# A change to a kernel

A Trainium2 kernel in raw Bass. Each change is traced through the code before it is run; then its result is given, and at the end why.

## The inputs

From the reference program:

~~~python
D_MODEL = 1024
BATCH = 1
SEQ = 256
DEPTH = 2
N_MIXERS = 2
EPS = 1e-6
BLOCK = 128
RET_HEADS = D_MODEL // 256
RET_DK = 256
RET_DV = 2 * RET_DK
RET_QK = RET_HEADS * RET_DK
RET_V = RET_HEADS * RET_DV
RET_IN = 2 * RET_QK + 2 * RET_V
ROPE_BASE = 10000.0
SB_HEADS = D_MODEL // 64
SB_DH = 64
SB_IN = 3 * SB_HEADS * SB_DH
D_FF = 2816
CONV_W = 3
DEPTH_2 = 1
D_MIX = D_MODEL
D_MLSTM = D_MIX // 2
D_MOBA = D_MIX - D_MLSTM
MLSTM_HEADS = 4
MLSTM_HEAD_DIM = D_MLSTM // MLSTM_HEADS
MLSTM_CHUNK = 64
CONV_WIDTH = 4
MOBA_HEADS = 8
MOBA_HEAD_DIM = D_MOBA // MOBA_HEADS
MOBA_BLOCK = 256
MOBA_TOPK = 3
MOBA_Q_CHUNK = 32
N_GROUPS = 4
EXPERTS_PER_GROUP = 8
N_EXPERTS = N_GROUPS * EXPERTS_PER_GROUP
EXPERT_TOPK = 2
D_EXPERT = 512
MOE_ROW_BLOCK = 256
IN_COLS = 4 * D_MLSTM + 2 * MLSTM_HEADS + 3 * D_MOBA
_drawn_inputs = setup_inputs
def setup_inputs(seed=0):
    out = dict(first_inputs(seed))
    for name, value in second_inputs(seed + 1).items():
        if name != "x":
            out[name + "_2"] = value
    return out
def setup_inputs(seed=0):
    import zlib
    import numpy as np
    out = dict(_drawn_inputs(seed))
    spreads = {}
    factors = {'sb_norm': 3.939,
     'b_ada_2': 3.206,
     'g_norm1_2': 8.0,
     'b_conv_2': 128.002,
     'g_mlstm_head_2': 8.0,
     'g_norm2_2': 4.693,
     'b_router_group_2': 64.0,
     'b_router_expert_2': 8.0,
     'g_final_2': 20.82}
    for name, (base, spread) in spreads.items():
        noise = np.random.default_rng([zlib.crc32(name.encode()), seed]).standard_normal(out[name].shape)
        drawn = base * np.exp(spread * noise) if base else spread * noise
        out[name] = __import__('jax').numpy.asarray(drawn.astype(out[name].dtype))
    for name, factor in factors.items():
        out[name] = (out[name] * factor).astype(out[name].dtype)
    return out
~~~

## The kernel

This version passes the check below. Parts that the changes do not touch are left out, as marked.

~~~python
from contextlib import ExitStack
import numpy as np
import concourse.bass as bass
from concourse import mybir
P = 128
D = 1024
T = 256
NT = T // P
KD = D // P
C = 512
EPS = 1e-6
RH, RDK, RDV = 4, 256, 512
RV = RH * RDV
SH, SDH = 16, 64
FF = 2816
FP = FF // P
LH, LDH = 4, 128
MH, MDH = 8, 64
# ... lines 19 to 24 left out
TRI = 3 * P
# ... lines 26 to 28 left out
I32 = mybir.dt.int32
U32 = mybir.dt.uint32
ALU = mybir.AluOpType
ACT = mybir.ActivationFunctionType
# ... lines 33 to 39 stand in the diff
NCONST = _at
NKEPT = CONST["iota"][1]
SMALL = {}
_at = 0
for _name, _n in (("ret_norm", KD), ("sb_norm", KD), ("ffn_norm", 2 * KD), ("g1", KD), ("g2", KD), ("c", KD),
# ... lines 45 to 48 left out
NSMALL = _at
def shape_constants():
    i = np.arange(P)
    s, t = i[:, None], i[None, :]
    out = np.zeros((P, NCONST), np.float32)
    def put(name, value):
        a, b = CONST[name]
# ... lines 56 to 62 stand in the diff
    decay = np.zeros((P, RH, TRI))
    for h in range(RH):
        log_g = np.log(1.0 - 2.0 ** (-5.0 - h))
        diag = np.where(s <= t, np.exp((t - s) * log_g), 0.0)
        decay[:, h] = np.concatenate([diag, np.exp((t - s + P) * log_g), diag], 1) * RDK ** -0.5
# ... lines 68 to 74 left out
def rows(w):
    return w.rearrange("(k p) n -> p k n", p=P)
def weight_plan(A):
    units = []
    def wide(phase, slot, w, c0):
        units.append((phase, slot, [((0, KD), (0, C), rows(w)[:, :, c0:c0 + C])]))
# ... lines 81 to 91 left out
    for u in range(4):
        wide("ret_qk", u % 2, A["ret_w_in"][0], u * C)
    for u in range(8):
        wide("ret_vg", u % 2, A["ret_w_in"][0], (4 + u) * C)
    for u, s in enumerate((2, 0, 1, 2)):
# ... lines 97 to 106 stand in the diff
    ffn_down(1, (2, 0, 1, 2, 0, 1))
    gates = 4 * LH * LDH
    for c0, s in zip((0, C, gates + 8, gates + 8 + C, 2 * C, 3 * C, gates + 8 + 2 * C), (2, 0, 1, 2, 0, 1, 2)):
        wide("mix_in", s, A["w_in_2"][0], c0)
# ... lines 111 to 113 left out
class Link:
    def __init__(self, eng, sem):
        self.eng, self.sem, self.n, self.off = eng, sem, 0, None
    def __call__(self, ins):
        ins.then_inc(self.sem, 1)
        self.n += 1
        self.eng.wait_ge(self.sem, self.n if self.off is None else self.off + self.n)
    def enter(self, i, per):
        self.start, self.per, self.off = self.n, per, i * per
    def leave(self, trips):
        assert self.n - self.start == self.per, (self.n - self.start, self.per)
        self.n, self.off = self.start + trips * self.per, None
def build(nc, A, out):
    units = weight_plan(A)
# ... lines 128 to 130 left out
    halves, count, n_halves = {}, {}, 0
    for phase, ns in phases.items():
        tail = units[ns[-1]][2][0][1]
        halves[phase], count[phase] = n_halves, 2 * len(ns) - (1 if tail == 2 else 0)
        n_halves += count[phase]
    PROJECTIONS = ("ret_out", "down0", "sb_out", "down1", "mix_out")
    holder, before = [None] * 6, []
# ... lines 138 to 140 left out
    with ExitStack() as ctx:
        def sb(name, shape, dt=F32):
            return ctx.enter_context(nc.sbuf_tensor(name, shape, dt))
        names = set()
        def sem(name):
            assert name not in names
            names.add(name)
            return ctx.enter_context(nc.semaphore(name))
        ring = [sb(f"ring{s}", [P, KD * C]) for s in range(3)]
        x = sb("x", [P, NT, D])
        xn = sb("xn", [P, NT, D])
        hT = sb("hT", [P, KD, T])
        const = sb("const", [P, NKEPT])
        small = sb("small", [P, NSMALL])
        stat = sb("stat", [P, 64])
        credit = sb("credit", [P, 8])
# ... lines 157 to 162 left out
        with ExitStack() as moved:
            moved.enter_context(nc.sbuf_tensor("pad0", [P, 1152], F32))
            selT = moved.enter_context(nc.sbuf_tensor("selection_turned", [P, T], F32R))
# ... lines 166 to 171 stand in the diff
            hTl = split.enter_context(nc.sbuf_tensor("h_low", [P, KD, T], F32R))
            w_hi = [split.enter_context(nc.sbuf_tensor(f"w_high{i}", [P, KD, T], F32R)) for i in range(2)]
            w_lo = [split.enter_context(nc.sbuf_tensor(f"w_low{i}", [P, KD, T], F32R)) for i in range(2)]
        ring += [sb(f"ring{s}", [P, KD * C]) for s in range(3, 6)]
        wide = [r[:, :].rearrange("p (k n) -> p k n", k=KD) for r in ring]
        tall = [r[:, :].rearrange("p (k n) -> p k n", k=4) for r in ring]
        def carve(start, *dims):
            n = int(np.prod(dims))
            assert start + n <= ARENA, (start, dims)
            v = arena[:, start:start + n]
            if len(dims) == 2:
                v = v.rearrange("p (a b) -> p a b", a=dims[0])
            if len(dims) == 3:
                v = v.rearrange("p (a b c) -> p a b c", a=dims[0], b=dims[1])
            return v
        ps = ctx.enter_context(nc.psum_tensor("ps", [P, 8, C], F32))
        def k_(name):
            a, b = CONST[name]
            return const[:, a:b] if b <= NKEPT else arena[:, ARENA - NCONST + a:ARENA - NCONST + b]
# ... lines 191 to 197 stand in the diff
        tables_in = sem("tables_in")
        x_in, ident_in, const_in, small_in, row_in = [sem("x_in0"), sem("x_in1")], sem("ident_in"), sem("const_in"), sem("small_in"), sem("row_in")
        out_done, first_in, out_ready = sem("out_done"), sem("first_in"), sem("out_ready")
        x_new = sem("x_new")
        dve_chain, act_chain, over_chain = sem("dve_chain"), sem("act_chain"), sem("over_chain")
        norm_ss, norm_ms, norm_sd, norm_xn = sem("norm_ss"), sem("norm_ms"), sem("norm_sd"), sem("norm_xn")
        norm_tr, norm_ha, norm_hv = sem("norm_tr"), sem("norm_ha"), sem("norm_hv")
        norm_hi, norm_lo = sem("norm_high"), sem("norm_low")
        hi_done, lo_done, wide_mm = sem("hi_done"), sem("lo_done"), sem("wide_mm")
        src_hi, src_lo, tile0_mm = sem("src_high"), sem("src_low"), sem("tile0_mm")
# ... lines 208 to 302 left out
        def tiles_normed(pe, r, k):
            pe.wait_ge(norm_lo, 4 * N_TR[r] + k // 2 + 1)
# ... lines 305 to 330 left out
        def split_high(act, phase, h, i=None, per=0):
            n, m = phases[phase][h // 2], halves[phase] + h
            slot, off = units[n][1], (0 if i is None else i * (per // 4 * 16 * len(units[n][2])))
            if phase == "ret_qk" and h == 0:
                act.wait_ge(first_in, 16)
            else:
                act.wait_ge(ring_in[slot], off + arrivals(n))
            if m >= 2:
                act.wait_ge(wide_mm, (m - 1) if i is None else i * per + (m - 1))
            for raw, (hi,) in pieces(phase, slot, h, (w_hi[m % 2],)):
                nc.scalar.activation(hi, raw, ACT.Copy).then_inc(hi_done, 1)
        def split_low(dve, phase, h, i=None, per=0, eng=nc.vector):
            n, m = phases[phase][h // 2], halves[phase] + h
            slot = units[n][1]
            for c, (raw, (hi, lo)) in enumerate(pieces(phase, slot, h, (w_hi[m % 2], w_lo[m % 2]))):
                dve.wait_ge(hi_done, (2 * m + c + 1) if i is None else i * (2 * per) + (2 * m + c + 1))
                last = eng.tensor_tensor(lo, raw, hi.bitcast(F32), ALU.subtract)
            last.then_inc(lo_done, 1)
        def src_count(phase, h):
            return sum(count[p] for p in PROJECTIONS[:PROJECTIONS.index(phase)]) + h
        def src_high(act, phase, src, h, ready):
            act.wait_ge(*ready(h))
            ks = slice(2 * (h % 4), 2 * (h % 4) + 2)
            nc.scalar.activation(hTh[:, ks, :], src[:, 2 * h:2 * h + 2, :], ACT.Copy).then_inc(src_hi, 1)
        def src_low(dve, phase, src, h):
            dve.wait_ge(src_hi, src_count(phase, h) + 1)
            ks = slice(2 * (h % 4), 2 * (h % 4) + 2)
            nc.vector.tensor_tensor(hTl[:, ks, :], src[:, 2 * h:2 * h + 2, :], hTh[:, ks, :].bitcast(F32),
                                    ALU.subtract).then_inc(src_lo, 1)
        def project_act(act, phase, src, ready, done=0, between=None):
            n = count[phase]
            wide_done(act, halves[phase])
            for h in range(done, min(4, n)):
                src_high(act, phase, src, h, ready)
            for h in range(n):
                if h + 2 < n:
                    wide_done(act, halves[phase] + h + 1)
                    split_high(act, phase, h + 2)
                if h + 4 < n:
                    src_high(act, phase, src, h + 4, ready)
                if between is not None:
                    between(h)
        def project_dve(dve, phase, src, between=None, done=0):
            n = count[phase]
            for h in range(done, min(4, n)):
                src_low(dve, phase, src, h)
            for h in range(n):
                if h + 2 < n:
                    split_low(dve, phase, h + 2)
                if h + 4 < n:
                    src_low(dve, phase, src, h + 4)
                if between is not None:
                    between(h)
        def wide_done(eng, n, i=None, per=0):
            eng.wait_ge(wide_mm, n if i is None else i * per + n)
        def split_ready(pe, phase, h, i=None, per=0):
# ... lines 387 to 394 stand in the diff
                        tiles_normed(nc.tensor, r, k)
                    hi, lo = w_hi[buf][:, k, f * P:(f + 1) * P], w_lo[buf][:, k, f * P:(f + 1) * P]
                    nc.tensor.matmul(o, hi, hTh[:, k, :], start=(k == 0), stop=False)
# ... lines 398 to 413 stand in the diff
            for h in range(n):
                if between is not None:
                    between(h)
                buf = split_ready(pe, phase, h)
                pe.wait_ge(src_lo, src_count(phase, h) + 1)
                w = [b[:, :, :].rearrange("p k n -> p (k n)") for b in (w_hi[buf], w_lo[buf])]
                for t in range(NT):
                    for kc in range(2):
                        first, end = (h == 0 and kc == 0), (h == n - 1 and kc == 1)
                        hi, lo = (s[:, 2 * (h % 4) + kc, t * P:(t + 1) * P] for s in (hTh, hTl))
                        for a, b, c in ((hi, 0, 0), (hi, 1, 1), (lo, 0, 2)):
                            for half in range(2):
                                cols = slice(kc * D + half * C, kc * D + (half + 1) * C)
                                last = nc.tensor.matmul(ps[:, 4 + 2 * t + half, :], a, w[b][:, cols],
                                                        start=(first and c == 0), stop=(end and c == 2))
                    if h == n - 1 and t == 0:
                        last.then_inc(tile0_mm, 1)
                last.then_inc(wide_mm, 1)
# ... lines 432 to 460 left out
        r_s, r_d, r_o, r_sq, r_ms, r_sd, r_y, r_t, r_ta, r_tv = (
            sem("r_" + n) for n in ("scores", "decayed", "o", "squares", "means", "roots", "y", "turned",
# ... lines 463 to 466 left out
        ada_acc = carve(8704, 12 * C)
# ... lines 468 to 470 left out
        up_id, up_cv, up_free, up_si, up_h = (
            sem("up_" + n) for n in ("identity", "convolved", "free", "silu", "h"))
        ada_in = [sem("ada_in0"), sem("ada_in1")]
        perm_in = sem("perm_in")
# ... lines 475 to 496 stand in the diff
        om = carve(5128, NT, C)
        va = carve(6152, NT, C)
        hm = carve(7176, NT, C)
        mixT = xn[:, :, :].rearrange("p a (b t) -> p (a b) t", t=T)
# ... lines 501 to 577 left out
        def _(sp):
# ... lines 579 to 614 left out
            def last_downs(r):
                N = TILES * (r + 1) - 2
# ... lines 617 to 621 left out
                for e in range(2):
                    dst, src, done = expert_tile(N + e)
                    sp.dma_start(dst[:, 2:4, :], src[:, 2:4, :]).then_inc(done, 16)
            for N in range(NS):
# ... lines 626 to 632 left out
                dst, src, done = expert_tile(N)
# ... lines 634 to 653 left out
        def _(pool):
# ... lines 655 to 666 left out
            def ada_load(nb, kh):
                pool.dma_start(ada_w[kh], w_ada[:, 4 * kh:4 * kh + 4, bass.ds(nb * C, C)]).then_inc(ada_in[kh], 16)
            pool.wait_ge(wide_mm, 2)
# ... lines 670 to 672 left out
            with pool.Fori(1, NB) as nb:
                for kh in range(2):
                    pool.wait_ge(ada_used, nb * 2 + (kh - 1))
                    ada_load(nb, kh)
            pool.wait_ge(ada_used, 2 * NB)
            pool.wait_ge(ada_ms, 2)
            for m in range(4):
                pool.dma_start(modr[:, m * KD:(m + 1) * KD],
                               msum[32 * m:32 * m + 1, :].rearrange("a (p k) -> a p k", p=P)).then_inc(mods_in, 16)
# ... lines 682 to 701 stand in the diff
            pool.dma_start(bg[0:LH, 0:1], A["b_gates_2"][0:1, 0:LH].rearrange("a h -> h a")).then_inc(mix_small, 16)
            pool.dma_start(bg[0:LH, 1:2], A["b_gates_2"][0:1, LH:2 * LH].rearrange("a h -> h a")).then_inc(mix_small, 16)
            pool.dma_start(ghead, A["g_mlstm_head_2"][0:1, :].broadcast_to([P, C])).then_inc(mix_small, 16)
            pool.dma_start(sel4[0:LH, :, :].rearrange("p a b -> p (a b)"), A["sel4"]).then_inc(mix_small, 16)
# ... lines 706 to 708 left out
            pool.wait_ge(lo_done, halves["mix_out"])
# ... lines 710 to 712 left out
            pool.dma_start(wr[:, :, 0:NG], A["w_router_group_2"][0].rearrange("(p k) n -> p k n", p=P)).then_inc(r_in, 16)
            pool.dma_start(wr[:, :, NG:], A["w_router_expert_2"][0].rearrange("(p k) n -> p k n", p=P)).then_inc(r_in, 16)
# ... lines 715 to 717 left out
        def _(pe):
            pe.wait_ge(ident_in, 16)
            norm_pe(pe, 0)
            with pe.Fori(0, 2) as i:
                for h in range(4):
                    buf = split_ready(pe, "ret_qk", h, i, 4)
                    pe.wait_ge(rqk_free, i * 4 + (h + 1))
                    by_feature(h, buf, None if h else 0).then_inc(wide_mm, 1)
            with pe.Fori(0, 4) as i:
                for b in range(2):
                    pe.wait_ge(rvg_fa, i * 2 + (b + 1))
                    pe.wait_ge(rvg_fv, i * 2 + (b + 1))
                    for c in range(2):
                        buf = split_ready(pe, "ret_vg", 2 * b + c, i, 4)
# ... lines 732 to 782 left out
            def ffn(l):
                with pe.Fori(0, 5) as i:
                    for h in range(4):
                        buf = split_ready(pe, f"up{l}", h, i, 4)
                        pe.wait_ge(up_free, i * 4 + ((FP + 4) * l + h + 1))
                        by_feature(h, buf, None if h else 2 * l + 1).then_inc(wide_mm, 1)
                        if l == 0:
                            pe.wait_ge(ada_in[h % 2], i * 32 + (16 * (h // 2) + 16))
                            if h % 2 == 0:
                                pe.wait_ge(ada_ev, i * 2 + (h // 2 + 1))
                            ada_part(4 + h // 2, h % 2)
                for h in (20, 21):
                    buf = split_ready(pe, f"up{l}", h)
                    pe.wait_ge(up_free, (FP + 4) * l + h + 1)
                    by_feature(h % 4, buf).then_inc(wide_mm, 1)
                    if l == 0:
                        pe.wait_ge(ada_in[h % 2], 16 * (NB - 1))
                        if h % 2 == 0:
                            pe.wait_ge(ada_ev, NB - 1)
                        ada_part(4, h % 2)
                def last_ada(h):
                    if h == 0:
                        pe.wait_ge(ada_ev, 2 + NB - 1)
                        pe.wait_ge(up_free, 4 + 20)
                        for half in range(2):
                            for m, q in enumerate((0, 1, 3, 4)):
                                last = nc.tensor.matmul(ps[32 * m:32 * (m + 1), 2 + half, :], ones[:, 0:32],
                                                        ada_acc[:, q * D + half * C:q * D + (half + 1) * C],
                                                        start=True, stop=True)
# ... lines 812 to 821 left out
            pe.wait_ge(const_in, 16)
            ffn(0)
            pe.wait_ge(ada_ev, 2 + NB)
            pe.wait_ge(x_new, update(1))
            for g, q in enumerate((2, 5)):
                for half in range(2):
                    last = nc.tensor.matmul(ps[:, 4 + 2 * g + half, :], ones,
                                            ada_acc[:, q * D + half * C:q * D + (half + 1) * C],
# ... lines 830 to 898 stand in the diff
            normed_whole(pe, 5)
            pe.wait_ge(mix_small, 80)
            for g in range(2):
# ... lines 902 to 906 left out
            for h in range(MIX):
                buf = split_ready(pe, "mix_in", h)
# ... lines 909 to 1115 left out
        def _(act):
# ... lines 1117 to 1156 left out
            for h in range(RH):
                ret_squares(h)
                if h >= 1:
                    ret_copy(h - 1)
                if h < 2:
                    split_high(act, "ret_out", h)
            ret_copy(RH - 1)
            project_act(act, "ret_out", yT, yT_ready)
            def ffn(l):
                def pair(b, j, off, split):
                    n = off + (2 * b + j)
                    w0, b0 = SMALL["conv_w"][0], SMALL["conv_b"][0]
                    act.wait_ge(wide_mm, off + (halves[f"up{l}"] + 2 * b + j + 1))
                    if split is not None:
                        split_high(act, f"up{l}", 2 * b + j + 2, split, 8)
                    elif b < 2:
                        split_high(act, f"up{l}", off + 2 * b + j + 2)
                    else:
                        if j == 1:
                            src_high(act, f"down{l}", hff, 0, hff_ready(l))
                        split_high(act, f"down{l}", j)
                        if j == 1:
                            src_high(act, f"down{l}", hff, 1, hff_ready(l))
                    for gv in range(2):
                        at = (l * 2 + gv) * FP
                        last = nc.scalar.activation(
                            cv[:, j, gv * T:(gv + 1) * T], ps[:, (2 * b + j) % 4, gv * T:(gv + 1) * T], ACT.Identity,
                            scale=small[:, bass.ds(n * 3 + (w0 + at * 3 + 2), 1)],
                            bias=small[:, bass.ds(n + (b0 + at), 1)])
                    last.then_inc(up_id, 1)
                    act.wait_ge(up_cv, off + (FP * l + 2 * b + j + 1))
                    nc.scalar.activation(cv[:, j, 0:T], cv[:, j, 0:T], ACT.Silu).then_inc(up_si, 1)
                    if l == 0 and j == 1:
                        act.wait_ge(ada_used, off + (2 * b + 2))
                        nc.scalar.activation(ada_acc[:, bass.ds(off * (C // 2) + b * C, C)], ps[:, 4 + b % 2, :], ACT.Copy)\
                            .then_inc(ada_ev, 1)
                if l == 0:
                    nc.scalar.activation(credit[:, 5:6], small[:, 0:1], ACT.Copy).then_inc(ada_ev, 2)
                with act.Fori(0, 2) as i:
                    nc.scalar.activation(credit[:, 7:8], small[:, 0:1], ACT.Silu)
                    for b in range(4):
                        for j in range(2):
# ... lines 1199 to 1202 left out
                def ada_rest(h):
                    if h == 1:
# ... lines 1205 to 1208 left out
                        nc.scalar.activation(msum[64:128, :].rearrange("p (h n) -> p h n", h=2), ps[64:128, 2:4, :],
                                             ACT.Copy).then_inc(ada_ms, 1)
                    if h == 6:
                        act.wait_ge(ada_used, 2 * NB)
                        nc.scalar.activation(ada_acc[:, (NB - 1) * C:NB * C], ps[:, 0, :], ACT.Copy).then_inc(ada_ev, 1)
                project_act(act, f"down{l}", hff, hff_ready(l), 2, None if l else ada_rest)
            split_high(act, "up0", 0)
            norm_act(act, 1)
# ... lines 1217 to 1264 stand in the diff
            split_high(act, "up1", 1)
            ffn(1)
            split_high(act, "mix_in", 0)
# ... lines 1268 to 1274 left out
            nc.scalar.activation(rows4[0:LH, 2, :], rows4[0:LH, 2, :], ACT.Ln, bias=1.0).then_inc(l_ln, 1)
            w0, b0 = SMALL["conv2_w"][0], SMALL["conv2_b"][0]
            for q in range(4):
# ... lines 1278 to 1281 left out
                for f in range(2):
                    n = 2 * q + f
                    last = nc.scalar.activation(cvm[:, f, :], ps[:, q, f * T:(f + 1) * T], ACT.Identity,
                                                scale=small[:, w0 + 4 * n + 3:w0 + 4 * n + 4],
                                                bias=small[:, b0 + n:b0 + n + 1])
# ... lines 1287 to 1315 left out
            for h in range(MH):
                act.wait_ge(b_mx, h + 1)
                for blk, (c0, c1) in enumerate(((0, P), (P, TRI))):
                    last = nc.scalar.activation(m_sc[h % 3][:, c0:c1], m_sc[h % 3][:, c0:c1], ACT.Exp,
                                                bias=mst[:, 4 * h + blk:4 * h + blk + 1],
# ... lines 1321 to 1393 left out
        def _(dve):
# ... lines 1395 to 1468 left out
            def ffn(l):
                base = (FP + 4) * l
                def pair(b, j, off, split):
# ... lines 1472 to 1500 left out
                    dve.wait_ge(up_free, off + (base + 4 + 2 * b + j + 1))
                    dve.wait_ge(up_si, off + (FP * l + 2 * b + j + 1))
# ... lines 1503 to 1507 left out
                            pair(b, j, i * 8, i)
                link.leave(2)
                for b in range(3):
# ... lines 1511 to 1517 stand in the diff
                mr = modr[:, :].rearrange("p (m k) -> p m k", m=4)
                dve.wait_ge(mods_in, 64)
                ba = b_ada.rearrange("p (m k) -> p m k", m=6)
                dve.wait_ge(perm_in, 16 * (2 + KD))
                for m, row in enumerate((ba[:, 0, :], ba[:, 1, :], perm[:, 0, :], perm[:, 1, :])):
                    last = nc.vector.tensor_tensor(mr[:, m, :], mr[:, m, :], row, ALU.add)
                link(last)
                for n, (sh, scl, g) in enumerate(((0, 1, s_("g1")), (2, 3, perm[:, 2, :]))):
                    nc.vector.tensor_copy(mods[:, 2 * n + 1, :], mr[:, sh, :])
# ... lines 1527 to 1584 stand in the diff
            norm_dve(dve, link, 3)
            nc.vector.memset(credit[:, 0:1], 0.0).then_inc(up_free, 4)
            split_norm(dve, 3, 1)
            split_low(dve, "up1", 1)
# ... lines 1589 to 1600 left out
            row = lambda n: rows4[0:LH, n, :]
# ... lines 1602 to 1928 left out
    A = {n[3:-5]: nc.dram_tensor(n, a.shape, mybir.dt.from_np(a.dtype), kind="ExternalInput").ap()
         for n, a in arrays.items()}
# ... lines 1931 to 1934 left out
~~~

## The check

Each version is built for the chip and then run in the instruction-level simulator with its race detector on. The run must end, and the outputs must be finite and agree with the reference within bounds. A version can fail by a data race, a semaphore race, a deadlock, NaN or inf, wrong values, a read of memory that it has not written, or a refusal by the build. The simulator fills memory that was never written with NaN and refuses most reads of bytes that still belong to an earlier tile.

## Change 1, to the kernel above

~~~diff
--- before.py
+++ after.py
@@ -33,7 +33,7 @@
 AX = mybir.AxisListType.X
 CONST = {}
 _at = 0
-for _name, _n in (("ident", P), ("ones", P), ("after", P), ("before", P), ("upto", P), ("future", TRI),
+for _name, _n in (("ident", P), ("ones", P), ("minus_from", P), ("before", P), ("upto", P), ("future", TRI),
                   ("iota", T), ("decay", RH * TRI), ("cos", 2 * T), ("sin", 2 * T)):
     CONST[_name] = (_at, _at + _n)
     _at += _n
@@ -56,7 +56,7 @@
         out[:, a:b] = value.reshape(P, b - a)
     put("ident", np.eye(P))
     put("ones", np.ones((P, P)))
-    put("after", (s > t))
+    put("minus_from", -1.0 * (s >= t))
     put("before", (s < t))
     put("upto", (s <= t))
     put("future", np.concatenate([np.where(t > s, NEG, 0.0), np.zeros((P, P)), np.where(t > s, NEG, 0.0)], 1))
@@ -97,10 +97,12 @@
         down("ret_out", s, A["ret_w_out"][0], 4 * u, 4)
     ffn_up(0, (0, 1))
     ffn_down(0, (2, 1, 0, 2, 1, 0))
-    for u in range(4):
-        wide("sb_qk", (2, 1)[u % 2], A["sb_w_in"][0], u * C)
     for u in range(2):
         wide("sb_v", (2, 1)[u], A["sb_w_in"][0], (4 + u) * C)
+    w = rows(A["sb_w_in"][0])
+    for u in range(4):
+        units.append(("sb_qk", (2, 1)[u % 2], [((0, KD), (0, T), w[:, :, u * T:(u + 1) * T]),
+                                               ((0, KD), (T, C), w[:, :, D + u * T:D + (u + 1) * T])]))
     for u, s in enumerate((0, 2)):
         down("sb_out", s, A["sb_w_out"][0], 4 * u, 4)
     ffn_up(1, (1, 0))
@@ -166,6 +168,9 @@
             moved.enter_context(nc.sbuf_tensor("pad1", [P, 1024], F32))
             y_hi = moved.enter_context(nc.sbuf_tensor("y_high", [P, D], F32R))
             y_lo = moved.enter_context(nc.sbuf_tensor("y_low", [P, D], F32R))
+            moved.enter_context(nc.sbuf_tensor("pad2", [P, 16000 - 4480], F32))
+            ident_r = moved.enter_context(nc.sbuf_tensor("ident_rounded", [P, P], F32R))
+            hide = moved.enter_context(nc.sbuf_tensor("hide", [P, 2, P], F32R))
         arena = sb("arena", [P, ARENA])
         with ExitStack() as split:
             hTh = split.enter_context(nc.sbuf_tensor("h_high", [P, KD, T], F32R))
@@ -191,7 +196,7 @@
         def s_(name):
             a, b = SMALL[name]
             return small[:, a:b]
-        ident, ones, after, before_m, upto = (k_(n) for n in ("ident", "ones", "after", "before", "upto"))
+        ident, ones, minus_from, before_m, upto = (k_(n) for n in ("ident", "ones", "minus_from", "before", "upto"))
         iota = k_("iota")
         ring_in = [sem(f"ring_in{s}") for s in range(9)]
         half_in = [sem(f"half_in{e}") for e in range(2)]
@@ -387,8 +392,8 @@
             m = halves[phase] + h
             pe.wait_ge(lo_done, (m + 1) if i is None else i * per + (m + 1))
             return m % 2
-        def by_feature(bank, buf, r=None):
-            for f in range(2):
+        def by_feature(bank, buf, r=None, fs=(0, 1)):
+            for f in fs:
                 o = ps[:, bank, f * T:(f + 1) * T]
                 for k in range(KD):
                     if r is not None and f == 0 and k % 2 == 0:
@@ -398,16 +403,18 @@
                     nc.tensor.matmul(o, hi, hTl[:, k, :], start=False, stop=False)
                     last = nc.tensor.matmul(o, lo, hTh[:, k, :], start=False, stop=(k == KD - 1))
             return last
-        def by_token(bank, buf, c):
+        def by_token(bank, buf, c, r=None):
             wh, wl = by_rows(w_hi[buf]), by_rows(w_lo[buf])
             for t in range(NT):
                 o = ps[:, bank + t, :]
-                for r in range(KD // 2):
-                    k = c * (KD // 2) + r
+                for row in range(KD // 2):
+                    k = c * (KD // 2) + row
+                    if r is not None and t == 0 and k % 2 == 0:
+                        tiles_normed(nc.tensor, r, k)
                     hi, lo = hTh[:, k, t * P:(t + 1) * P], hTl[:, k, t * P:(t + 1) * P]
-                    nc.tensor.matmul(o, hi, wh[:, r, :], start=(k == 0), stop=False)
-                    nc.tensor.matmul(o, hi, wl[:, r, :], start=False, stop=False)
-                    last = nc.tensor.matmul(o, lo, wh[:, r, :], start=False, stop=(k == KD - 1))
+                    nc.tensor.matmul(o, hi, wh[:, row, :], start=(k == 0), stop=False)
+                    nc.tensor.matmul(o, hi, wl[:, row, :], start=False, stop=False)
+                    last = nc.tensor.matmul(o, lo, wh[:, row, :], start=False, stop=(k == KD - 1))
             return last
         def project(pe, phase, between=None):
             n = count[phase]
@@ -475,22 +482,24 @@
         ada_used, ada_ev, ada_zero, ada_mods, ada_ms, mods_in, ada_gsum, ada_gate, ada_c, bias_in = (
             sem("ada_" + n) for n in ("used", "evicted", "zero", "mods", "mods_row", "mods_in", "gate_sum", "gate", "c",
                                       "bias_in"))
-        def sb_extra(buf):
-            flat = buf[:, :, :].rearrange("p a b -> p (a b)")
-            return [flat[:, 2 * TRI * i:2 * TRI * (i + 1)].rearrange("p (a b) -> p a b", a=2) for i in range(2)]
         sqk = carve(0, 8, C)
         sqk_t = sqk.rearrange("p a (b t) -> p (a b) t", b=2)
         sv = carve(4096, NT, D)
-        z_b = [carve(6144 + 768 * i, 2, TRI) for i in range(2)] + sb_extra(xn)
-        l_b = [carve(7680 + 768 * i, 2, TRI) for i in range(2)] + sb_extra(hT)
-        sp_b = [carve(9216 + 768 * i, 2, TRI) for i in range(2)]
-        a_b = [carve(10752 + 768 * i, 2, TRI) for i in range(2)]
+        l_b = [carve(6144 + 768 * i, 2, TRI) for i in range(2)]
+        sp_b = [carve(7680 + 768 * i, 2, TRI) for i in range(2)]
+        a_b = [carve(9216 + 768 * i, 2, TRI) for i in range(2)]
         soT = carve(12288, KD, T)
-        sqk_fa, sqk_fv, sv_a, sv_v = (
-            sem("s_" + n) for n in ("qk_fa", "qk_fv", "v_a", "v_v"))
-        s_z, s_zc, s_l, s_sp, s_m1, s_ex, s_la, s_a, s_m2, s_o, s_ot = (
-            sem("s_" + n) for n in ("z", "zcopy", "log", "softplus", "masked", "excl", "log_a", "a", "a_masked",
-                                    "o", "oT"))
+        minus_ones = carve(16000 + 3 * P, P)
+        GROUPS = SH // 2
+        sqk_fa, sqk_fv, sv_a, sv_v, s_hide = (
+            sem("s_" + n) for n in ("qk_fa", "qk_fv", "v_a", "v_v", "hide"))
+        s_z, s_l, s_sp, s_in, s_a, s_o, s_ot = (
+            sem("s_" + n) for n in ("z", "log", "softplus", "summed", "a", "o", "oT"))
+        def z_bank(g):
+            return 0 if g == GROUPS - 1 else 2 + 2 * (g % 2)
+        def o_region(g):
+            bank, at = (z_bank(g), 0) if g >= GROUPS - 2 else (6 + g // 2 % 2, g % 2 * T)
+            return ps[:, bank, at:at + T]
         qkm = carve(0, 2 * LH, T)
         qka = carve(2048, 2 * MH // 2, T)
         vm = carve(4096, NT, LH * (LDH + 1))
@@ -682,20 +691,6 @@
             for g, m in enumerate((2, 5)):
                 pool.dma_start(gates[:, g, :], A["b_ada_2"][0:1, m * D:(m + 1) * D].broadcast_to([P, D]))\
                     .then_inc(bias_in, 16)
-            def mask(buf, g, ready, done):
-                pool.wait_ge(ready, g + 1)
-                diag = buf[:, :, :].rearrange("p h (b t) -> p h b t", b=3)[:, :, 0:3:2, :]
-                m = before_m.unsqueeze(1).unsqueeze(1).broadcast_to([P, 2, 2, P])
-                nc.gpsimd.tensor_tensor(diag, diag, m, ALU.mult).then_inc(done, 1)
-            pool.wait_ge(const_in, 16)
-            for g in range(0, SH // 2, 2):
-                for d in range(2):
-                    mask(sp_b[d], g + d, s_sp, s_m1)
-                if g >= 2:
-                    for d in range(2):
-                        mask(a_b[d], g - 2 + d, s_a, s_m2)
-            for d in range(2):
-                mask(a_b[d], SH // 2 - 2 + d, s_a, s_m2)
             pool.wait_ge(x_new, update(2))
             pool.dma_start(w8, A["w_in_2"][0].rearrange("(k p) n -> p k n", p=P)[:, :, 4 * LH * LDH:4 * LH * LDH + 8])\
                 .then_inc(mix_small, 16)
@@ -830,69 +825,87 @@
                                             start=True, stop=True)
             last.then_inc(ada_gsum, 1)
             norm_pe(pe, 2)
-            with pe.Fori(0, 2) as i:
-                for h in range(4):
-                    buf = split_ready(pe, "sb_qk", h, i, 4)
-                    pe.wait_ge(sqk_fv if h % 2 else sqk_fa, i * 2 + (h // 2 + 1))
-                    by_feature(h, buf, None if h else 2).then_inc(wide_mm, 1)
-            pe.wait_ge(ada_gate, 4)
             for h in range(4):
                 buf = split_ready(pe, "sb_v", h)
-                by_token(4 + 2 * (h // 2), buf, h % 2).then_inc(wide_mm, 1)
+                by_token(2 * (h // 2), buf, h % 2, 2 if h < 2 else None).then_inc(wide_mm, 1)
             def sb_z(g):
+                pe.wait_ge(sqk_fa, g // 2 + 1)
+                pe.wait_ge(sqk_fv, g // 2 + 1)
                 if g == 0:
-                    pe.wait_ge(sqk_fa, 2 + 4)
-                    pe.wait_ge(sqk_fv, 2 + 4)
+                    pe.wait_ge(sv_a, 2)
+                    pe.wait_ge(sv_v, 2)
+                    pe.wait_ge(s_hide, 1)
+                    pe.wait_ge(ada_gate, 4)
                 if g >= 2:
-                    pe.wait_ge(s_zc, g - 1)
+                    pe.wait_ge(s_a, g - 1)
                 for hh in range(2):
                     rows = slice(hh * SDH, (hh + 1) * SDH)
                     q, k = sqk_t[rows, g, :], sqk_t[rows, KD + g, :]
-                    bank = 2 * (g % 2) + hh
-                    nc.tensor.matmul(ps[:, bank, 0:T], k[:, 0:P], q, start=True, stop=True)
-                    last = nc.tensor.matmul(ps[:, bank, T:TRI], k[:, P:T], q[:, P:T], start=True, stop=True)
+                    z = ps[:, z_bank(g) + hh, :]
+                    nc.tensor.matmul(z[:, 0:T], k[:, 0:P], q, start=True, stop=True)
+                    nc.tensor.matmul(z[:, T:TRI], k[:, P:T], q[:, P:T], start=True, stop=True)
+                for hh in range(2):
+                    diag = ps[:, z_bank(g) + hh, 0:TRI].rearrange("p (b t) -> p b t", b=3)[:, 0:3:2, :]
+                    last = nc.tensor.matmul(diag, ident_r[:, :], hide[:, :, :], start=False, stop=True, skip_group_check=True)
                 last.then_inc(s_z, 1)
-            def sb_excl(g):
-                pe.wait_ge(s_m1, g + 1)
-                if g == 0:
-                    pe.wait_ge(sv_a, 2)
-                    pe.wait_ge(sv_v, 2)
-                else:
-                    pe.wait_ge(s_la, g)
+            def sb_sum(g):
+                pe.wait_ge(s_sp, g + 1)
                 for hh in range(2):
-                    sp = sp_b[g % 2][:, hh, :]
-                    nc.tensor.matmul(ps[:, 4 + hh, 0:T], after, sp[:, 0:T], start=True, stop=False)
-                    nc.tensor.matmul(ps[:, 4 + hh, P:T], ones, sp[:, T:TRI], start=False, stop=True)
-                    last = nc.tensor.matmul(ps[:, 4 + hh, T:TRI], after, sp[:, T:TRI], start=True, stop=True)
-                last.then_inc(s_ex, 1)
+                    z, sp = ps[:, z_bank(g) + hh, :], sp_b[g % 2][:, hh, :]
+                    nc.tensor.matmul(z[:, 0:T], minus_from, sp[:, 0:T], start=False, stop=True, skip_group_check=True)
+                    nc.tensor.matmul(z[:, P:T], minus_ones, sp[:, T:TRI], start=False, stop=True, skip_group_check=True)
+                    last = nc.tensor.matmul(z[:, T:TRI], minus_from, sp[:, T:TRI], start=False, stop=True,
+                                            skip_group_check=True)
+                last.then_inc(s_in, 1)
             def sb_o(g):
-                pe.wait_ge(s_m2, g + 1)
-                if g >= 2:
-                    pe.wait_ge(s_ot, g - 1)
+                pe.wait_ge(s_a, g + 1)
+                if 4 <= g < GROUPS - 2:
+                    pe.wait_ge(s_ot, g - 3)
                 for hh in range(2):
                     h = 2 * g + hh
                     a = a_b[g % 2][:, hh, :]
-                    o = ps[hh * SDH:(hh + 1) * SDH, 6 + g % 2, :]
-                    nc.tensor.matmul(o[:, 0:T], sv[:, 0, h * SDH:(h + 1) * SDH], a[:, 0:T], start=True, stop=False)
+                    o = o_region(g)[hh * SDH:(hh + 1) * SDH, :]
+                    nc.tensor.matmul(o[:, 0:T], sv[:, 0, h * SDH:(h + 1) * SDH], a[:, 0:T], start=True, stop=False,
+                                     skip_group_check=True)
                     last = nc.tensor.matmul(o[:, P:T], sv[:, 1, h * SDH:(h + 1) * SDH], a[:, T:TRI],
-                                            start=False, stop=True)
+                                            start=False, stop=True, skip_group_check=True)
                 last.then_inc(s_o, 1)
-            GROUPS = SH // 2
-            for g in range(4):
+            for u in range(4):
+                buf = split_ready(pe, "sb_qk", 2 * u)
+                if u:
+                    pe.wait_ge(sqk_fa, u)
+                else:
+                    pe.wait_ge(sv_a, 1)
+                    pe.wait_ge(sv_v, 1)
+                by_feature(0, buf, None, (0,))
+                if u >= 1:
+                    sb_z(2 * u - 2)
+                    sb_z(2 * u - 1)
+                by_feature(0, buf, None, (1,)).then_inc(wide_mm, 1)
+                if u >= 2:
+                    sb_o(2 * u - 4)
+                    sb_o(2 * u - 3)
+                buf = split_ready(pe, "sb_qk", 2 * u + 1)
+                if u:
+                    pe.wait_ge(sqk_fv, u)
+                by_feature(1, buf, None, (0,))
+                if u >= 1:
+                    sb_sum(2 * u - 2)
+                by_feature(1, buf, None, (1,)).then_inc(wide_mm, 1)
+                if u >= 1:
+                    sb_sum(2 * u - 1)
+            for g in (6, 7):
                 sb_z(g)
-            for g in range(0, GROUPS, 2):
-                sb_excl(g)
-                if g >= 2:
-                    sb_o(g - 2)
-                    sb_o(g - 1)
-                sb_excl(g + 1)
-                for z in (g + 4, g + 5):
-                    if z < GROUPS:
-                        sb_z(z)
-            sb_o(GROUPS - 2)
-            sb_o(GROUPS - 1)
-            pe.wait_ge(s_ot, SH // 2)
-            project(pe, "sb_out")
+            for g in (4, 5):
+                sb_o(g)
+            pe.wait_ge(s_ot, 6)
+            def last_groups(h):
+                for g in (6, 7):
+                    if h == 1:
+                        sb_sum(g)
+                    if h == 2:
+                        sb_o(g)
+            project(pe, "sb_out", last_groups)
             norm_pe(pe, 3)
             ffn(1)
             norm_pe(pe, 5)
@@ -1217,48 +1230,52 @@
             split_norm(act, 1, 0)
             split_high(act, "up0", 1)
             ffn(0)
-            split_high(act, "sb_qk", 0)
+            split_high(act, "sb_v", 0)
             norm_act(act, 2)
-            nc.scalar.activation(credit[:, 4:5], small[:, 0:1], ACT.Copy).then_inc(sqk_fa, 2)
             split_norm(act, 2, 0)
-            split_high(act, "sb_qk", 1)
-            for h in range(8):
-                wide_done(act, halves["sb_qk"] + h + 1)
-                if h % 2 == 0:
-                    nc.scalar.activation(sqk[:, h, :], ps[:, h % 4, :], ACT.Copy).then_inc(sqk_fa, 1)
-                split_high(act, *(("sb_qk", h + 2) if h < 6 else ("sb_v", h - 6)))
+            split_high(act, "sb_v", 1)
             for h in range(4):
                 wide_done(act, halves["sb_v"] + h + 1)
                 if h % 2:
                     u = h // 2
-                    nc.scalar.activation(sv[:, 0, u * C:(u + 1) * C], ps[:, 4 + 2 * u, :], ACT.Copy).then_inc(sv_a, 1)
-                if h < 2:
-                    split_high(act, "sb_v", h + 2)
+                    nc.scalar.activation(sv[:, 0, u * C:(u + 1) * C], ps[:, 2 * u, :], ACT.Copy).then_inc(sv_a, 1)
+                split_high(act, *(("sb_v", h + 2) if h < 2 else ("sb_qk", h - 2)))
             def sb_log(gs):
                 for g in gs:
-                    z = ps[:, 2 * (g % 2):2 * (g % 2) + 2, 0:TRI]
                     act.wait_ge(s_z, g + 1)
-                    if g >= 4:
-                        act.wait_ge(s_la, g - 3)
-                    link(nc.scalar.activation(l_b[g % 4], z, ACT.Abs, scale=SDH ** -0.5))
-                    nc.scalar.activation(z_b[g % 4], z, ACT.Copy, scale=SDH ** -0.5).then_inc(s_zc, 1)
-                    link(nc.scalar.activation(l_b[g % 4], l_b[g % 4], ACT.Exp, scale=-1.0))
+                    if g >= 2:
+                        act.wait_ge(s_sp, g - 1)
+                    link(nc.scalar.activation(l_b[g % 2], ps[:, z_bank(g):z_bank(g) + 2, 0:TRI], ACT.Abs))
+                    link(nc.scalar.activation(l_b[g % 2], l_b[g % 2], ACT.Exp, scale=-1.0))
                 for g in gs:
-                    nc.scalar.activation(l_b[g % 4], l_b[g % 4], ACT.Ln, bias=1.0).then_inc(s_l, 1)
-            def sb_exp(g):
-                act.wait_ge(s_la, g + 1)
-                nc.scalar.activation(a_b[g % 2], a_b[g % 2], ACT.Exp).then_inc(s_a, 1)
-            act.wait_ge(mods_in, 64)
-            sb_log((0, 1))
-            sb_log((2, 3))
-            for g in range(0, SH // 2, 2):
-                sb_exp(g)
-                sb_exp(g + 1)
-                if g + 4 < SH // 2:
-                    sb_log((g + 4, g + 5))
-                if g >= 4:
-                    split_high(act, "sb_out", g // 2 - 2)
-            project_act(act, "sb_out", soT, soT_ready)
+                    nc.scalar.activation(l_b[g % 2], l_b[g % 2], ACT.Ln, bias=1.0).then_inc(s_l, 1)
+            def sb_exp(gs):
+                for g in gs:
+                    act.wait_ge(s_in, g + 1)
+                    if g >= 2:
+                        act.wait_ge(s_o, g - 1)
+                    nc.scalar.activation(a_b[g % 2], ps[:, z_bank(g):z_bank(g) + 2, 0:TRI], ACT.Exp).then_inc(s_a, 1)
+            for u in range(4):
+                if u >= 2:
+                    sb_exp((2 * u - 4, 2 * u - 3))
+                if u >= 1:
+                    sb_log((2 * u - 2, 2 * u - 1))
+                wide_done(act, halves["sb_qk"] + 2 * u + 1)
+                split_high(act, *(("sb_qk", 2 * u + 2) if u < 3 else ("sb_out", 0)))
+                nc.scalar.activation(sqk[:, u, :], ps[:, 0, :], ACT.Copy, scale=SDH ** -0.5).then_inc(sqk_fa, 1)
+                wide_done(act, halves["sb_qk"] + 2 * u + 2)
+                split_high(act, *(("sb_qk", 2 * u + 3) if u < 3 else ("sb_out", 1)))
+            src_high(act, "sb_out", soT, 0, soT_ready)
+            sb_exp((4, 5))
+            src_high(act, "sb_out", soT, 1, soT_ready)
+            sb_log((6, 7))
+            src_high(act, "sb_out", soT, 2, soT_ready)
+            wide_done(act, halves["sb_out"] + 1)
+            split_high(act, "sb_out", 2)
+            sb_exp((6, 7))
+            wide_done(act, halves["sb_out"] + 2)
+            split_high(act, "sb_out", 3)
+            src_high(act, "sb_out", soT, 3, soT_ready)
             split_high(act, "up1", 0)
             norm_act(act, 3)
             split_norm(act, 3, 0)
@@ -1511,7 +1528,7 @@
                     for j in range(2):
                         pair(b, j, 16, None)
                 project_dve(dve, f"down{l}", hff, None, 2)
-                split_low(dve, ("sb_qk", "mix_in")[l], 0)
+                split_low(dve, ("sb_v", "mix_in")[l], 0)
                 residual(dve, f"down{l}")
             ffn(0)
             def modulations():
@@ -1527,58 +1544,53 @@
                     link(nc.vector.scalar_tensor_tensor(out=mods[:, 2 * n, :], in0=mr[:, scl, :], scalar=1.0,
                                                         in1=g, op0=ALU.add, op1=ALU.mult))
             norm_dve(dve, link, 2)
-            nc.vector.memset(credit[:, 0:1], 0.0).then_inc(sqk_fv, 2)
             split_norm(dve, 2, 1)
-            split_low(dve, "sb_qk", 1)
+            split_low(dve, "sb_v", 1)
             dve.wait_ge(ada_gsum, 1)
             dve.wait_ge(bias_in, 32)
             for half in range(4):
                 gt = gates[:, half // 2, (half % 2) * C:(half % 2 + 1) * C]
                 nc.vector.tensor_tensor(gt, ps[:, 4 + half, :], gt, ALU.add).then_inc(ada_gate, 1)
-            for h in range(8):
-                if h % 2:
-                    wide_done(dve, halves["sb_qk"] + h + 1)
-                    nc.vector.tensor_copy(sqk[:, h, :], ps[:, h % 4, :]).then_inc(sqk_fv, 1)
-                split_low(dve, *(("sb_qk", h + 2) if h < 6 else ("sb_v", h - 6)))
+            nc.vector.tensor_copy(ident_r[:, :], ident)
+            nc.vector.memset(minus_ones, -1.0)
+            for b in range(2):
+                last = nc.vector.tensor_scalar(hide[:, b, :], before_m, -1.0, 2.0 ** 99, ALU.add, ALU.mult)
+            last.then_inc(s_hide, 1)
             for h in range(4):
                 if h % 2:
                     wide_done(dve, halves["sb_v"] + h + 1)
                     u = h // 2
-                    nc.vector.tensor_copy(sv[:, 1, u * C:(u + 1) * C], ps[:, 5 + 2 * u, :]).then_inc(sv_v, 1)
-                if h < 2:
-                    split_low(dve, "sb_v", h + 2)
-            def sb_softplus(g):
-                dve.wait_ge(s_zc, g + 1)
-                dve.wait_ge(s_l, g + 1)
-                if g >= 2:
-                    dve.wait_ge(s_ex, g - 1)
-                nc.vector.scalar_tensor_tensor(out=sp_b[g % 2], in0=z_b[g % 4], scalar=0.0, in1=l_b[g % 4],
-                                               op0=ALU.max, op1=ALU.add).then_inc(s_sp, 1)
-            def sb_log_a(g):
-                link(nc.vector.scalar_tensor_tensor(out=z_b[g % 4], in0=z_b[g % 4], scalar=0.0, in1=l_b[g % 4],
-                                                    op0=ALU.min, op1=ALU.subtract))
-                dve.wait_ge(s_ex, g + 1)
-                if g >= 2:
-                    dve.wait_ge(s_o, g - 1)
-                nc.vector.tensor_tensor(a_b[g % 2], z_b[g % 4], ps[:, 4:6, 0:TRI], ALU.subtract).then_inc(s_la, 1)
-            def sb_copy(g):
-                dve.wait_ge(s_o, g + 1)
-                nc.vector.tensor_copy(soT[:, g, :], ps[:, 6 + g % 2, 0:T]).then_inc(s_ot, 1)
-            for g in range(0, SH // 2, 2):
-                sb_softplus(g)
-                sb_softplus(g + 1)
-                dve.wait_ge(s_sp, g + 2)
-                sb_log_a(g)
-                sb_log_a(g + 1)
-                if g >= 2:
-                    sb_copy(g - 2)
-                    sb_copy(g - 1)
-            split_low(dve, "sb_out", 0)
-            sb_copy(SH // 2 - 2)
-            sb_copy(SH // 2 - 1)
+                    nc.vector.tensor_copy(sv[:, 1, u * C:(u + 1) * C], ps[:, 2 * u + 1, :]).then_inc(sv_v, 1)
+                split_low(dve, *(("sb_v", h + 2) if h < 2 else ("sb_qk", h - 2)))
+            def sb_softplus(gs):
+                for g in gs:
+                    dve.wait_ge(s_l, g + 1)
+                    if g >= 2:
+                        dve.wait_ge(s_in, g - 1)
+                    nc.vector.scalar_tensor_tensor(out=sp_b[g % 2], in0=ps[:, z_bank(g):z_bank(g) + 2, 0:TRI], scalar=0.0,
+                                                   in1=l_b[g % 2], op0=ALU.max, op1=ALU.add).then_inc(s_sp, 1)
+            def sb_copy(gs):
+                for g in gs:
+                    dve.wait_ge(s_o, g + 1)
+                    nc.vector.tensor_copy(soT[:, g, :], o_region(g)).then_inc(s_ot, 1)
+            for u in range(4):
+                if u >= 2:
+                    sb_copy((2 * u - 4, 2 * u - 3))
+                if u >= 1:
+                    sb_softplus((2 * u - 2, 2 * u - 1))
+                split_low(dve, *(("sb_qk", 2 * u + 2) if u < 3 else ("sb_out", 0)))
+                wide_done(dve, halves["sb_qk"] + 2 * u + 2)
+                nc.vector.tensor_copy(sqk[:, 4 + u, :], ps[:, 1, :]).then_inc(sqk_fv, 1)
+                split_low(dve, *(("sb_qk", 2 * u + 3) if u < 3 else ("sb_out", 1)))
             src_low(dve, "sb_out", soT, 0)
-            split_low(dve, "sb_out", 1)
-            project_dve(dve, "sb_out", soT, None, 1)
+            sb_copy((4, 5))
+            src_low(dve, "sb_out", soT, 1)
+            sb_softplus((6, 7))
+            src_low(dve, "sb_out", soT, 2)
+            split_low(dve, "sb_out", 2)
+            split_low(dve, "sb_out", 3)
+            sb_copy((6, 7))
+            src_low(dve, "sb_out", soT, 3)
             modulations()
             split_low(dve, "up1", 0)
             residual(dve, "sb_out")
~~~

### Trace

**Step 1. The diff in order.**
- The constant `after` becomes `minus_from` = -1·(s >= t), same width.
- The plan puts `sb_v` before `sb_qk`. Each `sb_qk` unit now holds 256 q columns and 256 k columns.
- `ident_rounded` and `hide` (F32R) are placed by pads.
- `by_feature` gets `fs`; `by_token` gets `r`.
- The arena is recarved (`l_b`, `sp_b`, `a_b`, `minus_ones`), with new names `z_bank`, `o_region` and `s_in`.
- The Pool masks are removed.
- The PE order is new: `sb_v` in banks 0-3, z in 2-5 (the last group in 0-1), o in 6, 7, 2 and 0. Masks and sums are accumulated onto z in PSUM.
- ACT and DVE are reordered; `z_b` and ACT's `mods_in` wait go.

**Step 2. Constants and algebra.** Previously log a = min(z,0) - l - sum over s > t of softplus. Since min(z,0) - l = z - softplus(z), that equals z minus the sum over s >= t, which is what `minus_from` gives. `hide` is (before - 1)·2^99: 0 where s < t, otherwise -2^99. A hidden logit gives softplus 0 and exp 0. The algebra holds if every `start=False` matmul adds to z.

**Step 3. Placement.** The pads sum 1152 + 256 + 1024 + 1024 + 1024 = 4480 columns, and `pad2` reaches 16000. `ident_r` takes 16000-16128, `hide` 16128-16384, and `minus_ones` starts at 16000 + 384 = 16384. These are disjoint and are written before `s_hide`. The total `ARENA` and the other tenants there are in omitted lines. `l_b` ends at 7680, `sp_b` at 9216, `a_b` at 10752, below `soT` at 12288. `ada_acc` quarters 2 and 5 start at 10752 and 13824; their last printed reads precede `ada_gsum`, which DVE waits for.

**Step 4. First projection.** Does `by_token(0, ...)` read unfinished hT tiles? For h=0 it waits at k=0 and 2, for h=1 at k=4 and 6, all at t=0; t=1 reuses tiles already waited for. The banks of the norm's transposes are in omitted lines, so their reuse stays unjudged.

**Step 5. z in PSUM, group 0.** `z_bank(0)` is 2. For hh=0, `z = ps[:, 2, :]` is one bank of 512 fp32 columns. PE issues in this order:
- `matmul(z[:, 0:T], ..., start=True, stop=True)`: bits of bank 2 are cleared, columns 0-255 written, their bits set.
- `matmul(z[:, T:TRI], ..., start=True, stop=True)`: columns 256-383.
- `matmul(diag, ident_r, hide, start=False, ...)`: columns 0-127 and 256-383.

Does the third add in both blocks? The Trainium skill's PSUM page says a `first_mm` matmul clears the written-bits of the whole 2 KiB bank on the quadrants it writes, whichever columns it names, and that a later matmul without the flag overwrites where the bit is clear. Both matmuls write all 128 partitions of bank 2. After the second, columns 0-255 keep their data with bits clear; only 256-383 are set.

The `hide` matmul therefore adds on 256-383 but replaces z on 0-127 with 0 or -2^99. The logits of the first diagonal block are lost.

**Step 6. The sum on the same bank.** Bits are now set on 0-127 and 256-383 and clear on 128-255. In between, ACT and DVE only read. `sb_sum` issues `matmul(z[:, 0:T], minus_from, sp[:, 0:T], start=False, ...)`. Columns 0-127 add to the mask values, while 128-255 are overwritten by minus the summed softplus. `minus_ones` then adds to 128-255. The exponent for key block 0 and query block 1 has lost its z. Columns 256-383 are right.

Could an earlier set bit save this? No: the second `start=True` runs in every `sb_z`, immediately before the mask. `skip_group_check=True` does not change the flags. The old `sb_excl` also opened `T:TRI` with `start=True`, but only after everything for 0-255 had been accumulated.

**Step 7. Other groups.** Group 3 uses banks 4 and 5, group 6 uses 2 and 3, group 7 uses 0 and 1. The pair of starts is the same in each, so all 16 heads are affected. The values remain finite: columns 0-127 hold 0 or -2^99 minus sums, and 128-255 hold negative sums, so exp lies in [0, 1].

**Step 8. o regions.** `sb_o(0)` writes bank 6 columns 0-255 and `sb_o(1)` writes 256-511. Its second `start=True` clears bits of a finished group, so no data is lost. But `s_o` = 1 releases DVE's `tensor_copy(soT[:, 0, :], o_region(0))` while `sb_o(1)` waits only for `s_a` 2. PE can write bank 6 while DVE reads it in the same quadrants. The PSUM page counts that as a collision even for disjoint columns. It depends on timing, and on whether the check works by bank or by bytes. For g=4 the wait `s_ot` 1 also leaves `sb_copy(1)` free to overlap in bank 6.

**Step 9. Waits.** For u=0 PE waits for `sv_a` and `sv_v` 1 before bank 0. For u=3 it needs `sqk_fa` and `sqk_fv` 3, each raised once per u. In the tail, `sb_z(7)` needs `s_a` 6; ACT's `sb_exp((4, 5))` needs `s_in` 5 and 6 and `s_o` 3 and 4, all issued by PE in u=3. `project` h=0 needs `src_lo` + 1, given by DVE before `sb_copy((4, 5))`. At h=1 the sums need `s_sp` 7 and 8, and `sb_exp((6, 7))` follows `split_high` 2, which needs only the first `wide_mm`. At h=2 `sb_o` needs `s_a` 7 and 8. `src_low` 3 needs `src_hi` 4, after `s_ot` 8. No cycle appears.

**Step 10. Removed waits.** ACT's `mods_in` 64 no longer precedes `l_b`. Pool's DMAs read `msum`, whose place is in omitted lines, so no race is established. DVE still waits for `mods_in` in `modulations`. The Pool masks go together with `s_m1` and `s_m2`, and their users go too.

**Step 11. Weighing.** The cleared bits of steps 5 and 6 act on every schedule and remove the logits from two of three blocks in every head. The bank 6 overlap is a possible earlier stop but depends on timing and on the check's granularity. The forecast is finite, wrong outputs.

Verdict before the run: it gives wrong values (chance of passing: 6 in 100).

### Result

The version failed with a data race.

~~~text
PsumBankConflict: PSUM bank conflict (core 0): DVE READ(ps) and the earlier PE WRITE(ps) both use PSUM bank 6, partitions 0-31, and nothing orders them: the earlier instruction is PE instruction #2874 and engine DVE is only synchronized with PE instructions through #2872.
Prior Instruction I-2592 :  PE Matmult out=[dt.float32@ps_set+3456:[[4096, 64], [1, 128]]] in=[dt.float32@arena_set+10240:[[17472, 128], [1, 128]], dt.float32@arena_set+5248:[[17472, 128], [1, 64]]] start_tensor_calc=False stop_tensor_calc=True tile_size=(128, 64) tile_position=(0, 0) 
Current Instruction I-9259 : DVE TensorCopy wait:S[s_o]>=1 out=[dt.float32@arena_set+12288:[[17472, 128], [1, 256]]] in=[dt.float32@ps_set+3072:[[4096, 128], [1, 256]]]  update:S[s_oT]++1
~~~

## Trying a fix

Step 8 found it: DVE's copy from `ps` column 3072 needs only `s_o` 1, while `sb_o(1)` (PE #2874, column 3456) writes bank 6. Copies must follow the bank's pair; `sb_o(4)` must follow both copies. Steps 5 and 6 name a second fault, the repeated `start=True`, also mended.

~~~diff
--- before.py
+++ after.py
@@ -844,5 +844,5 @@
                     z = ps[:, z_bank(g) + hh, :]
                     nc.tensor.matmul(z[:, 0:T], k[:, 0:P], q, start=True, stop=True)
-                    nc.tensor.matmul(z[:, T:TRI], k[:, P:T], q[:, P:T], start=True, stop=True)
+                    nc.tensor.matmul(z[:, T:TRI], k[:, P:T], q[:, P:T], start=False, stop=True, skip_group_check=True)
                 for hh in range(2):
                     diag = ps[:, z_bank(g) + hh, 0:TRI].rearrange("p (b t) -> p b t", b=3)[:, 0:3:2, :]
@@ -861,5 +861,5 @@
                 pe.wait_ge(s_a, g + 1)
                 if 4 <= g < GROUPS - 2:
-                    pe.wait_ge(s_ot, g - 3)
+                    pe.wait_ge(s_ot, g // 2 * 2 - 2)
                 for hh in range(2):
                     h = 2 * g + hh
@@ -1572,5 +1572,5 @@
             def sb_copy(gs):
                 for g in gs:
-                    dve.wait_ge(s_o, g + 1)
+                    dve.wait_ge(s_o, g + 1 if g >= GROUPS - 2 else g // 2 * 2 + 2)
                     nc.vector.tensor_copy(soT[:, g, :], o_region(g)).then_inc(s_ot, 1)
             for u in range(4):
~~~

Copies of groups 0 to 5 now start only after both writers of their bank, and `sb_o(4)` waits for `s_ot` 2, already due from the copies in u=2, so no cycle arises. The one remaining start per z bank leaves columns 256-383 clear for overwriting and keeps the bits of 0-255. The risks are arena tenants in left-out lines and the simulator's handling of the bits. Chance of passing: 77 in 100.

The patched version passed the check.

In the simulator the patched version shows no race and gives values within bounds; it was not run on a chip. The new wait in `sb_copy` cures the race and orders no more than the shared banks need. The new count in `sb_o(4)` orders nothing new: PE's `sb_sum(4)` already waits for `s_sp` 5, and DVE raises that only after the copies of groups 0 to 3. The wait in `sb_copy` gives up the overlap of the copies of groups 0, 2 and 4 with the next group's `sb_o`. No run tested the `start=False` edit alone, so it is not proven by itself.

## Why change 1 failed

The rule is from the Trainium skill's PSUM page: two engines are to be kept apart by bank and quadrant, not by address. Before the change, `ps[..., 6 + g % 2, :]` gave neighbouring groups different banks, and `pe.wait_ge(s_ot, g - 1)` held PE until the bank's last copy was done.

On a chip, a TensorE write and a VectorE read there at the same time raise `PSUM_COLLISION`, and the colliding read mostly returns wrong data. Whether the two overlap in time on a chip is not run.

The trace in hindsight. Step 8 reached the exact pair. It went wrong in saying that the fault "depends on timing, and on whether the check works by bank or by bytes". Step 11 then ranked it below the values. The stated check names a race detector, and the message speaks of what "nothing orders", not of overlapping cycles. `wait_ge(s_o, g + 1)` against the lone `s_a` wait of `sb_o(1)` already showed the missing order, and the PSUM page counts by bank and quadrant. The final outputs are compared only after the run, so the race is met first. Step 8 was also wrong that the wait for `s_ot` 1 leaves `sb_copy(1)` free to overlap `sb_o(4)`: PE issues `sb_sum(4)` before `sb_o(4)`, `sb_sum(4)` waits for `s_sp` 5, and DVE issues `sb_softplus` of group 4 after `sb_copy((0, 1))` and `sb_copy((2, 3))`.

Steps 5 and 6 named a second fault: `start=True` on `z[:, T:TRI]` clears the bits of columns 0-255. No printed run isolates it. By the PSUM page's rule it stands, and the patched version does not have it: that matmul now has `start=False` and overwrites where the bits are clear.

A slip of wording: step 3 calls 2 and 5 "quarters" of `ada_acc`, which is read in six parts of D columns; its offsets are right.

To carry over. When a change packs two results into one PSUM bank, check that every other engine's write to that bank and quadrant, not only to the columns read, is ordered before or after the read, directly or through a chain of waits. Rank an access that no wait orders ahead of an error seen only when outputs are compared.
